# A change to a kernel

A Trainium2 kernel in raw Bass. Each change is traced through the code before it is run; then its result is given, and at the end why.

## The inputs

From the reference program:

~~~python
D_MODEL = 1024
BATCH = 1
SEQ = 256
DEPTH = 1
CTX_LEN = 256
GRID_W = 64
D_MIX = D_MODEL
RW_WIDTH = D_MIX // 2
RW_HEAD = 64
RW_HEADS = RW_WIDTH // RW_HEAD
DECAY_LORA = 64
AAA_LORA = 64
MLA_WIDTH = D_MIX - RW_WIDTH
MLA_HEADS = 8
QK_NOPE = 64
QK_ROPE = 32
QK_DIM = QK_NOPE + QK_ROPE
V_HEAD = MLA_WIDTH // MLA_HEADS
Q_LORA = 384
KV_LORA = 256
AXIS_DIM = QK_ROPE // 2
ROPE_THETA = 10000.0
Q_BLOCK = 128
NORM_EPS = 1e-6
LNX_EPS = 64e-5
ATTN_SCALE = QK_DIM ** -0.5
N_SHIFT = 3 * RW_WIDTH + 2 * DECAY_LORA + 2 * AAA_LORA
MLA_LAT = Q_LORA + KV_LORA + QK_ROPE
D_IN = N_SHIFT + RW_WIDTH + MLA_LAT + MLA_WIDTH
SPLITS = (N_SHIFT, N_SHIFT + RW_WIDTH, N_SHIFT + RW_WIDTH + MLA_LAT)
DEPTH_2 = 2
CHUNK = 64
N_META = 16
N_HEADS = 8
N_KV_HEADS = 2
HEAD_DIM = 128
KV_GROUP = N_HEADS // N_KV_HEADS
ATTN_WIDTH = N_HEADS * HEAD_DIM
IDX_HEADS = 8
IDX_DIM = 64
TOPK_MAX = 256
Q_BLOCK_2 = 64
RNN_WIDTH = D_MODEL
RNN_BLOCKS = 8
RNN_BLOCK_DIM = RNN_WIDTH // RNN_BLOCKS
def setup_inputs(seed=0):
    out = dict(first_inputs(seed))
    for name, value in second_inputs(seed + 1).items():
        if name != "x":
            out[name + "_2"] = value
    return out
def setup_inputs(seed=0):
    import zlib
    import numpy as np
    out = dict(_drawn_inputs(seed))
    spreads = {}
    factors = {'rw_w2': 7.85,
     'rw_a0': 3.393,
     'rw_kk': 3.256,
     'rw_ka': 3.158,
     'rw_lnx_g': 2.97,
     'rw_lnx_b': 4.525,
     'mla_q_norm_g': 8.0,
     'mla_kv_norm_g': 5.397,
     'mix_norm_g_2': 2.793,
     'q_norm_g_2': 8.0,
     'k_norm_g_2': 8.0,
     'rnn_ba_2': 8.0,
     'rnn_bx_2': 8.0,
     'conv_dw_b_2': 4.258,
     'conv_ln_g_2': 6.856,
     'conv_ln_b_2': 6.216,
     'ffn_norm_g_2': 4.344}
    for name, (base, spread) in spreads.items():
        noise = np.random.default_rng([zlib.crc32(name.encode()), seed]).standard_normal(out[name].shape)
        drawn = base * np.exp(spread * noise) if base else spread * noise
        out[name] = jnp.asarray(drawn.astype(out[name].dtype))
    for name, factor in factors.items():
        out[name] = (out[name] * factor).astype(out[name].dtype)
    return out
~~~

## The kernel

This version passes the check below. Parts that the changes do not touch are left out, as marked.

~~~python
from contextlib import ExitStack
import numpy as np
import concourse.bass as bass
from concourse import mybir
F32 = mybir.dt.float32
ALU = mybir.AluOpType
ACT = mybir.ActivationFunctionType
AX_X = mybir.AxisListType.X
P = 128
D = 1024
KD = D // P
TX = 256
# ... lines 13 to 46 left out
CONST0 = [("ident", 128), ("ones", 128)]
# ... lines 48 to 58 left out
    at = 0
# ... lines 60 to 68 left out
def build(nc, x_h, const0_h, const1_h, const2_h, param1_h, param2_h, meta_h, w1_h, w2_h, out_h):
    with ExitStack() as ctx:
        def sb(name, shape):
            return ctx.enter_context(nc.sbuf_tensor(name, shape, F32))
        def sem(name):
            return ctx.enter_context(nc.semaphore(name))
        PS = ctx.enter_context(nc.psum_tensor("PS", [P, 8, 512], F32))
# ... lines 76 to 90 left out
            n = int(np.prod(shape))
            assert base + n <= ARENA, (base, n)
            return shaped(arena[:, base:base + n], *shape)
        def small(base, *shape):
            n = int(np.prod(shape))
            assert base + n <= 256, (base, n)
            return shaped(smalls[:, base:base + n], *shape)
        def const(buffer, spec, name, *shape):
            at, n = place(spec, name)
            return shaped(buffer[:, at:at + n], *(shape or (n,)))
        ident, ones = const(c0, CONST0, "ident"), const(c0, CONST0, "ones")
        def level_mask(d, l):
            i = 6 * d + l
            return H[:, i // 4, META + CH * (i % 4):META + CH * (i % 4) + CH]
        eye = H[:, 3, META:META + CH]
        blk, perm32 = const(cst, CONST1, "blk"), const(cst, CONST1, "perm32")
        mcos, msin = const(cst, CONST1, "mcos"), const(cst, CONST1, "msin")
        mask, lev = const(cst, CONST1, "mask", 2, 128), const(cst, CONST1, "lev", 6, CH)
        restart = const(cst, CONST1, "restart")
        norm_g, ada_b = const(par, PARAM1, "norm_g"), const(par, PARAM1, "ada_b")
        c_in, mu = const(par, PARAM1, "c"), const(par, PARAM1, "mu", 2, 14)
        w0, a0 = const(par, PARAM1, "w0", 2, 4), const(par, PARAM1, "a0", 2, 4)
        kk_g, ka, rk = const(par, PARAM1, "kk"), const(par, PARAM1, "ka"), const(par, PARAM1, "rk")
        lnx_g, lnx_b = const(par, PARAM1, "lnx_g"), const(par, PARAM1, "lnx_b")
        mq_g, mkv_g, final_g = (const(par, PARAM1, n) for n in ("q_g", "kv_g", "final_g"))
        XT = cut(0, KD, T1)
        KK = XT[:, :, 0:TX]
        REST = cut(4096, 11, TX)
        KVL = cut(6912, 3, T1)
        HT = cut(24832, KD, T1)
        ROWS = cut(33024, 24 * P)
        SQ1 = cut(12544, KD, T1)
        RS1 = cut(8448, T1)
        SH = cut(8448, 14, T1)
        BON = cut(8448 + 12 * T1, 4, TX)
        KDS = cut(15616, 4, TX)
        BKF = cut(16640, 2, 4, NCH, 2, CH)
        low = cut(23808, 1024)
        KSS, KSC = cut(16640, 4, T1), cut(18688, 4, T1)
        YF = cut(30976, 2, 4, TX)
        USH = cut(30976, 4, T1)
        DT, GATES = cut(33024, 2, 4, 512), (cut(37120, 4, T1), cut(28928, 4, T1))
        WDIAG = cut(28928, 2, 4, P)
        TA, TB = (cut(33024 + i * 2048, 4, T1) for i in range(2))
        QM, KM, VM = cut(24832, 8, TX), cut(26880, 8, T1), cut(30976, 4, 512)
        PTM, PM, MT1 = cut(37120, 2, 4, TX), cut(10496, 4, 512), cut(10496, 3, 512)
        LSQ, LSK = cut(28928, 3, TX), cut(29696, 2, T1)
        lent = ring[:, :, :].rearrange("p a b -> p (a b)")
        def lend(i, *shape):
            return shaped(lent[:, 512 * i:512 * i + int(np.prod(shape))], *shape)
        VU = lend(0, NCH, 4, 2, CH)
        XL = [lend(at, 2, 4, CH) for at in range(8, 12)] + [cut(38144, 2, 4, CH)]
        ZW = lend(12, 2, 2, 2, 4, CH)
        AS, RH, P1 = cut(11520, 2, 4, CH), cut(12032, 2, 4, CH), cut(38656, 2, 2 * CH)
        BKN = cut(24832, 2, 2, 4, 128)
        MKA, MRB, MRK = cut(26880, 2, 2, 4, CH), cut(27904, 2, 2, 4, CH), cut(28928, 2, 2, 4, CH)
        ST, SP = cut(29952, 2, 2, 4, CH), cut(7424, 2, 4, CH)
        AR, EX = [cut(at, 2, 4, 2, CH) for at in (14592, 37120, 10496)], cut(7936, 2, 4, CH)
        SC, MOD, G1 = small(0, KD, 2), small(16, 24, 2), small(64, KD, 2)
        C0, KA1, PC = small(80, 14), small(96, 4), small(100, 2, 4, NCH)
        EPSN = small(252, 2)
        FM = small(168, KD)
        MNEG, MSUM, MRS = small(204, 16), small(220, 16), small(236, 16)
        cosa, sina, cosi, sini = (const(cst, CONST2, n) for n in ("cosa", "sina", "cosi", "sini"))
        adm = const(cst, CONST2, "adm", 3, T2)
        q2 = [{n: const(par2[:, l, :], PARAM2, n) for n, _ in PARAM2} for l in range(LAYERS)]
        conv_w = [const(par2[:, l, :], PARAM2, "conv_w", KD, 4) for l in range(LAYERS)]
        dw_w = [const(par2[:, l, :], PARAM2, "dw_w", KD, 31) for l in range(LAYERS)]
        NT = cut(0, KD, T2)
        AT = cut(0, KD, T2)
        QIb = cut(2176, 4, T2)
        KIb = cut(3264, T2)
        Qb = cut(3536, KD, T2)
        Kb = cut(5712, 2, T2)
        Vb = cut(6256, 3, 256)
        XR = cut(7024, KD, T2 + 3)
        YG = cut(9224, KD, T2)
        CVA = cut(11400, KD, T2 + 30)
        CVG = cut(13816, KD, T2)
        GT = cut(15992, 24, T2)
        FA = cut(15992, FT, T2)
        ISC = cut(22520, 2, T2)
        BI = cut(23064, 2, T2)
        SB = cut(23608, 4, T2)
        PT = cut(24696, 3, 8, T2)
        U4, RG, IG = cut(31224, KD, T2), cut(33400, KD, T2), cut(35576, KD, T2)
        TQ = cut(37752, 4, T2)
        SQ2, RS2 = cut(24696, KD, T2), cut(26872, KD, T2)
        RL = cut(29048, 4, T2)
        GH = U4
        DEC = cut(7024, KD, T2)
        RSF, MIX, COSR, SINR, SQS, SQF = (RS2[:, i, :] for i in range(1, 7))
        MG = RG
        MTB = IG
        SG = cut(22520, 2, T2)
        KSW = SG[:, 0, :]
        WI, M8 = small(0, 2, 8), small(16, 8)
        WT, VR = TQ[64:72, 3, :], SB[:, 0:2, :]
        NM, SM, RSM = small(24, 4), small(28, 4), small(32, 4)
        CF, NCF, L1, L2, L3, L4 = (small(40 + 8 * i, 8) for i in range(6))
        EPSB = small(96, 1)
        CSQ = cut(11400, KD, T2)
        CSUM = TQ[:, 1:3, :]
        consts_in, consts1_in, params_in, x_in = (
            sem("consts_in"), sem("consts1_in"), sem("params_in"), sem("x_in"))
        slot_in = [sem(f"slot_in{i}") for i in range(RING)]
        tile_made, tile_kept = sem("tile_made"), sem("tile_kept")
        lora_in = sem("lora_in")
        c_sig, c_silu = sem("c_sig"), sem("c_silu")
        sq_ready, sums_ready, root_ready, mod_made = (
            sem("sq_ready"), sem("sums_ready"), sem("root_ready"), sem("mod_made"))
        h_ready = sem("h_ready")
        lat_sq, lat_sums, lat_root, lat_normed = (
            sem("lat_sq"), sem("lat_sums"), sem("lat_root"), sem("lat_normed"))
        mq_made, mq_kept, mk_made, mk_kept, mv_made, mv_kept = (
            sem("mq_made"), sem("mq_kept"), sem("mk_made"), sem("mk_kept"), sem("mv_made"), sem("mv_kept"))
        swap_made, roped = sem("swap_made"), sem("roped")
        ms_made, ms_max, ms_exp, mp_ready, mpt_made, mpt_kept, mo_made, mo_kept = (
            sem("ms_made"), sem("ms_max"), sem("ms_exp"), sem("mp_ready"), sem("mpt_made"),
            sem("mpt_kept"), sem("mo_made"), sem("mo_kept"))
        shifted, tanh_ready, bias_ready, lora_made, lora_kept = (
            sem("shifted"), sem("tanh_ready"), sem("bias_ready"), sem("lora_made"), sem("lora_kept"))
        dir_ready, gates_scaled = sem("dir_ready"), sem("gates_scaled")
        kk_sq, kk_sums, kk_var, kk_root = sem("kk_sq"), sem("kk_sums"), sem("kk_var"), sem("kk_root")
        pool_keys = sem("pool_keys")
        keys_ready, bon_in, bon_sums = sem("keys_ready"), sem("bon_in"), sem("bon_sums")
        steps_over, vt_made, vt_kept = sem("steps_over"), sem("vt_made"), sem("vt_kept")
        zeroed = [sem(f"zeroed{i}") for i in range(66)]
        SCAN_COUNTS = dict(
            a_made=NCH, a_kept=NCH, first_masked=NCH, first_ready=NCH, b_made=NCH, b_kept=NCH, t_made=NCH, t_kept=NCH, xl_ready=5 * NCH, z_ready=4 * NCH,
            p_made=5 * NCH, p_kept=5 * NCH, dz_made=5 * NCH, first_summed=NCH, w_ready=4 * NCH, bk_ready=NCH, v_made=NCH, rh_made=NCH - 1, rh_kept=NCH, yv_made=NCH // 2,
            u_made=NCH, u_kept=NCH, s_made=NCH - 1, s_kept=NCH - 1, sp_ready=NCH - 2, y_made=NCH // 2,
            y_kept=NCH // 2, r_made=NCH // 2, r_kept=NCH // 2, zf_ready=NCH, sums_made=NCH, exps_made=NCH, prepared=NCH)
        SCAN = [dict(zip(SCAN_COUNTS, zeroed[d * len(SCAN_COUNTS):])) for d in range(2)]
        SPENT = 2 * list(SCAN_COUNTS.values())
        pn_in, pn_mean, pn_sq, pn_var, pn_root, rw_ready = (
            sem("pn_in"), sem("pn_mean"), sem("pn_sq"), sem("pn_var"), sem("pn_root"), sem("rw_ready"))
        x1_made, x1_kept = sem("x1_made"), sem("x1_kept")
# ... lines 229 to 234 stand in the diff
            return slice(64 * h, 64 * h + 64)
        def by_chunk(ap):
            return ap.rearrange("p c (n t) -> p (c n) t", t=CH)
        def slots_of(ap, s):
            return ap[:, :, :, s, :].rearrange("p c n t -> p (c n) t")
        def two(ap):
            return ap.rearrange("p c (b t) -> p (c b) t", b=2)
        WIN_TILES = []
        for i in range(14):
            WIN_TILES.append((P, T1, USH[:, i % 4, :], ACT.Copy))
        for i in range(4):
            WIN_TILES.append((P, TX, REST[:, i, :], ACT.Silu))
        for i in range(3):
            WIN_TILES.append((P, TX, REST[:, 4 + i, :], ACT.Copy))
        for i in range(2):
            WIN_TILES.append((P, T1, KVL[:, i, :], ACT.Copy))
        WIN_TILES.append((32, T1, KVL[64:96, 2, :], ACT.Copy))
        for i in range(4):
            WIN_TILES.append((P, TX, REST[:, 7 + i, :], ACT.Silu))
        def keep_mla(act, j):
            act.wait_ge(mpt_made, j + 1)
            h, t = divmod(j, 2)
            if h >= 2 and t == 0:
                act.wait_ge(mo_made, h - 1)
            nc.scalar.activation(PTM[:, h % 2, :, P * t:P * t + P],
                                 PS[:, 6 + j % 2, :].rearrange("p (s q) -> p s q", s=4),
                                 ACT.Copy).then_inc(mpt_kept, 1)
        def mla_products(pe, h):
            pe.wait_ge(mpt_kept, 2 * h + 4)
            for j in range(2):
                if h:
                    pe.wait_ge(mo_kept, h - 1 + j)
                else:
                    pe.wait_ge(SCAN[j]["exps_made"], 1)
            for s in range(4):
                for j in range(2):
                    last = nc.tensor.matmul(PS[halves(j), j, 0:TX], VM[:, s, 64 * (h + j):64 * (h + j) + 64],
                                            PTM[:, j, s, :], start=s == 0, stop=s == 3)
                    if s == 3:
                        last.then_inc(mo_made, 1)
        def mla_out(dve, h):
            dve.wait_ge(mo_made, h + 1)
            o = REST[halves(h % 2), 7 + h // 2, :]
            nc.vector.tensor_tensor(o, o, PS[halves(h % 2), h % 2, 0:TX], ALU.mult).then_inc(mo_kept, 1)
        KSQ, RSK = cut(30136, 2, T2), cut(30680, 2, T2)
        consts2_in, params2_in, fm_ready, fn_added, mix_in, h_made = (
            sem("consts2_in"), sem("params2_in"), sem("fm_ready"), sem("fn_added"), sem("mix_in"), sem("h_made"))
        out_in = sem("out_in")
        LAYER_COUNTS = dict(
            made=END_M, kept=END_M, gained=2 * KD, gate_scaled=2, sq=2 * KD, added=2, sums=2, root=2, normed=2 * KD, wi_made=1, wi_kept=1, v_turned=3, v_kept=3, iswap=1, iswap2=1, iroped=2, logits=4,
            relu=4, relu_used=4, u4=1, lam_exp=1, lam_one=1, lam_ln=1, coef=1, decays=1, sq_in=1, b_root=1, rnn_over=1,
            qk_sq=1, qk_sums=3, qk_read=3, qk_root=1, qk_normed=1, swapped=3, swap_used=3, scores=6, max=6, exp=6,
            prob=6, pt_made=6, pt_kept=6, o_made=8, o_kept=8, conv_sum_in=1, conv_sum=1, conv_cent=1, conv_sq=1, conv_sq_in=1,
            conv_sq_sum=1, conv_root=1, conv_normed=1, conv_out=1, br_made=32, br_kept=32, merged=1, gate_made=FT,
            gate_kept=FT, up_made=FT, up_kept=FT, down_used=FT // 2, down_made=KD, h_added=KD)
        L = dict(zip(LAYER_COUNTS, zeroed))
# ... lines 291 to 334 left out
        def tensor_layers(pe, l):
            mm = nc.tensor.matmul
            B, NW = BASE[l], slice(0, T2)
            NQ = slice(first_token(l), T2)
# ... lines 339 to 355 left out
            for m in range(4):
# ... lines 357 to 364 left out
                if m == 0 and l == 0:
                    pe.wait_ge(fn_added, 1)
                    sum_parts(SQF, 4, slice(META, T2), fn_sums)
# ... lines 368 to 376 left out
            for i in range(8):
                if i == 1:
                    pe.wait_ge(L["kept"], B["kept"] + KI_M + 1)
                    for t in range(2):
                        last = nc.tensor.transpose(PS[:, 4, 8 * t:8 * t + 8], WT[:, META + P * t:META + P * t + P],
                                                   ident[64:72, 64:72])
                    last.then_inc(L["wi_made"], 1)
                if 2 <= i < 6:
                    t, g = divmod(i - 2, 2)
                    nk = slice(0, KEYS[t + 1])
# ... lines 387 to 403 left out
            for i in range(4):
                if i == 3:
                    pe.wait_ge(L["qk_read"], B["qk_read"] + 3)
                    pe.wait_ge(L["kept"], B["kept"] + V_M + 2)
                    for t, (at, n) in enumerate(KT):
                        for g in range(2):
                            last = nc.tensor.transpose(PS[0:n, 4 + t, P * g:P * g + P], VR[:, g, at:at + n], ident)
# ... lines 411 to 433 left out
            for r, (t, g) in enumerate(R):
# ... lines 435 to 443 left out
                for j in range(4):
                    for s, (at, n) in enumerate(key_tiles(t)):
                        last = nc.tensor.transpose(PS[0:n, 4 + j, P * s:P * s + rows], SB[0:rows, j, at:at + n],
                                                   ident[0:rows, 0:rows])
# ... lines 448 to 451 left out
            for g in range(2):
                if g:
                    pe.wait_ge(L["o_kept"], B["o_kept"] + 4)
                for j in range(4):
                    for s, (first, _) in enumerate(SEEN):
                        seen = slice(max(first, first_token(l)), T2)
# ... lines 458 to 526 left out
        def scalar_layers(act, l):
            a = nc.scalar.activation
            B, NW, q2l = BASE[l], slice(0, T2), q2[l]
            Q0 = first_token(l)
            NQ = slice(Q0, T2)
# ... lines 532 to 556 left out
            for i in range(4):
                keep(QI_M + i, QIb[:, i, NQ], ACT.Copy)
            def swap_halves(out, src, n):
                for lo in range(0, src.shape[0], 2 * n):
                    a(out[lo:lo + n], src[lo + n:lo + 2 * n], ACT.Copy, scale=-1.0)
                    last = a(out[lo + n:lo + 2 * n], src[lo:lo + n], ACT.Copy)
                return last
            act.wait_ge(L["made"], B["made"] + KI_M + 1)
            a(WT, PS[64:72, KI_M % 4, NW], ACT.Copy)
            for h in range(2):
                last = a(KIb[halves(h), :], PS[0:64, KI_M % 4, NW], ACT.Copy)
# ... lines 568 to 571 left out
            for i in range(8):
                if i == 1:
                    act.wait_ge(L["wi_made"], B["wi_made"] + 1)
                    a(WI.rearrange("p t h -> p (t h)"), PS[:, 4, 0:16], ACT.Copy).then_inc(L["wi_kept"], 1)
                if 2 <= i < 6:
                    nk = slice(0, KEYS[(i - 2) // 2 + 1])
# ... lines 578 to 581 left out
                for f in range(2):
                    m = CV_M + 2 * i + f
                    c = 2 * (i // 2) + f
                    if i % 2 == 0:
                        keep(m, CVA[:, c, 30:], ACT.Copy, nw=NW)
                    else:
                        keep(m, CVG[:, c, :], ACT.Sigmoid, nw=NW)
            for i in range(8):
                keep(Q_M + i, Qb[:, i, NQ], ACT.Copy)
            for i in range(2):
                keep(K_M + i, Kb[:, i, :], ACT.Copy, nw=NW)
# ... lines 593 to 596 left out
            for i in range(2):
                keep(V_M + i, VR[:, i, :], ACT.Copy, nw=NW)
            for i in range(8):
                if i == 7:
                    for t, (_, rows) in enumerate(KT):
                        act.wait_ge(L["v_turned"], B["v_turned"] + t + 1)
                        a(Vb[0:rows, t, :], PS[0:rows, 4 + t, 0:256], ACT.Copy).then_inc(L["v_kept"], 1)
                keep(XR_M + i, XR[:, i, 3:], ACT.Copy, nw=NW)
# ... lines 605 to 634 left out
            for r, (t, g) in enumerate(R):
# ... lines 636 to 647 left out
                for j in range(4):
                    h = 4 * g + j
                    whole = sum(n == P for _, n in key_tiles(t))
                    if whole:
                        last = a(PT[:, 0:whole, h, first:first + rows],
                                 PS[:, 4 + j, 0:P * whole].rearrange("p (s q) -> p s q", q=P), ACT.Copy)
                    for s, (_, n) in enumerate(key_tiles(t)):
                        if n < P:
                            last = a(PT[0:n, s, h, first:first + rows], PS[0:n, 4 + j, P * s:P * s + rows], ACT.Copy)
# ... lines 657 to 666 left out
            for h in range(8):
                act.wait_ge(L["o_made"], B["o_made"] + h + 1)
                a(AT[:, h, NQ], PS[:, 4 + h % 4, NQ], ACT.Copy).then_inc(L["o_kept"], 1)
# ... lines 670 to 698 left out
        def vector_layers(dve, l):
# ... lines 700 to 702 left out
            B, NW, q2l = BASE[l], slice(0, T2), q2[l]
            Q0 = first_token(l)
            NQ = slice(Q0, T2)
# ... lines 706 to 788 left out
            for i in range(4):
                t, g = divmod(i, 2)
                nk = slice(0, KEYS[t + 1])
# ... lines 792 to 887 left out
        def vector_branches(dve, l):
# ... lines 889 to 892 left out
            NQ = slice(first_token(l), T2)
# ... lines 894 to 939 left out
        def heads(c):
            return slice(CH * c, CH * c + CH)
        def scan_values(pe):
            for n in range(NCH):
                for c in range(4):
                    for h in range(2):
                        last = nc.tensor.matmul(PS[halves(1 - h), 4 + n // 2, 256 * (n % 2) + CH * c:256 * (n % 2) + CH * c + CH],
                                                SH[halves(h), 8 + c, CH * n:CH * n + CH], ident[halves(h), halves(h)],
# ... lines 948 to 976 left out
        def tensor_scan(pe):
# ... lines 978 to 1003 left out
            def turn(n, d):
# ... lines 1005 to 1010 left out
                for q in range(4):
                    last = nc.tensor.transpose(PS[:, 4 * d + 2, P * q:P * q + P],
                                               BKF[:, d, q, c, :, :].rearrange("p s t -> p (s t)"), ident)
# ... lines 1014 to 1162 left out
        def scalar_scan(act):
# ... lines 1164 to 1166 left out
            def keep_first(n, d):
# ... lines 1168 to 1171 left out
                a(AS[:, d], q4(PS[:, 4 * d + 2, 0:256]), ACT.Copy).then_inc(S["a_kept"], 1)
            def keep_product(n, l, d):
                S = SCAN[d]
                act.wait_ge(S["p_made"], 5 * n + l)
                a(P1[:, d], PS[:, 4 * d, 0:128], ACT.Copy).then_inc(S["p_kept"], 1)
            def keep_right_side(m, d):
                S = SCAN[d]
                act.wait_ge(S["rh_made"] if m else S["v_made"], m if m else 1)
                a(RH[:, d], q4(PS[:, 4 * d + 3, 0:256]), ACT.Copy).then_inc(S["rh_kept"], 1)
            def keep_solved(m, d):
                S = SCAN[d]
                act.wait_ge(S["u_made"], m + 1)
                for h in range(2):
                    last = a(VU[halves(h), chunk_at(d, m), :, h, :], q4(PS[halves(h), 4 * d + 2, 0:256]), ACT.Copy)
                last.then_inc(S["u_kept"], 1)
            def keep_turned(n, d):
# ... lines 1188 to 1191 left out
                a(BKN[:, n % 2, d], q4(PS[:, 4 * d + 2, :]), ACT.Copy).then_inc(S["t_kept"], 1)
            for d in range(2):
                keep_first(0, d)
            for n in range(NCH + 1):
                m = n - 1
                for l in range(1, 6):
# ... lines 1198 to 1216 left out
                    if l == 5 and m >= 4:
                        for d in range(2):
                            S, c = SCAN[d], chunk_at(d, m)
                            act.wait_ge(S["y_made"], m - 3)
                            a(YF[:, d, :, heads(c - 4)], q4(PS[:, 4 * d + 1, 256:512]), ACT.Copy).then_inc(S["y_kept"], 1)
# ... lines 1222 to 1329 left out
                                turned(n, l, d)
                    if l == 1 and 4 <= n < NCH:
                        for d in (1, 0):
                            output_part(n, d)
                    if l == 2 and n < NCH - 1:
                        for d in range(2):
                            prepare(dve, n + 1, d)
                    if l in (3, 4) and n < NCH - 1:
                        first_mask(n + 1, l - 3)
                        first_inverse(n + 1, l - 3)
                        first_turned(n + 1, l - 3)
                    if l == 5 and n < NCH - 1:
                        for d in range(2):
                            key_products(n + 1, d)
        block = ctx.enter_context(nc.Block())
        @block.sync
        def _(sp):
            sp.dma_start(par[:, 0:total(PARAM1)], param1_h).then_inc(params_in, 16)
            sp.dma_start(c0[:, :], const0_h).then_inc(consts_in, 16)
            for n in range(R1):
                if n >= RING:
                    slot_free(sp, n - RING)
                if n == WO1:
                    sp.wait_ge(steps_over, 4)
                sp.dma_start(ring[:, n % RING, :], w1_h[STREAM[n]]).then_inc(slot_in[n % RING], 16)
                if n == WIN + 1:
                    sp.dma_start(low, w1_h[LORA, :, 0:1024]).then_inc(lora_in, 16)
                    sp.dma_start(cst[:, 0:total(CONST1)], const1_h).then_inc(consts1_in, 16)
                    sp.dma_start(H[:, :, 0:META], meta_h).then_inc(consts2_in, 16)
                    for l in range(LAYERS):
                        sp.dma_start(par2[:, l, :], param2_h[l]).then_inc(params2_in, 16)
                if n == 1:
                    sp.dma_start(XT, x_h).then_inc(x_in, 16)
            sp.wait_ge(pn_var, 1)
            sp.dma_start(cst[:, 0:total(CONST2)], const2_h).then_inc(consts2_in, 16)
            sync_layers(sp)
        @block.tensor
        def _(pe):
            mm = nc.tensor.matmul
            pe.wait_ge(consts_in, 16)
            def decay_products(d):
                for t in range(4):
                    mm(PS[:, 4 + t, :], SH[halves(d), 12, P * t:P * t + P], low[halves(d), 0:512],
                       start=True, stop=False)
                    last = mm(PS[:, 4 + t, :], ones, WDIAG[:, d].rearrange("p c i -> p (c i)"),
                              start=False, stop=True)
                last.then_inc(lora_made, 1)
            def gate_products(d):
                for c in range(4):
                    last = mm(PS[:, 4 + c, :], low[halves(d), 512 + P * c:512 + P * c + P],
                              SH[halves(d), 13, :], start=True, stop=True)
                last.then_inc(lora_made, 1)
            pe.wait_ge(c_silu, 1)
            for n in range(ADA, WIN + 1):
                if n < WIN:
                    slot_wait(pe, n)
# ... lines 1386 to 1399 stand in the diff
                        mm_k = mm(PS[:, 4, :], ones, SQ1[:, k, :], start=k == 0, stop=k == KD - 1)
                    mm_k.then_inc(sums_ready, 1)
            last.then_inc(mod_made, 1)
            m = WIN
            for n in range(WIN, UQ):
                i = m - WIN
                if i == 2:
                    pe.wait_ge(lora_in, 16)
                    pe.wait_ge(tanh_ready, 1)
                    pe.wait_ge(bias_ready, 1)
                    decay_products(0)
                if i == 4:
                    pe.wait_ge(lora_kept, 1)
                    decay_products(1)
                if i == 6:
                    pe.wait_ge(lora_kept, 2)
                    pe.wait_ge(shifted, 2)
                    gate_products(0)
                if i == 8:
                    pe.wait_ge(lora_kept, 3)
                    gate_products(1)
                if i == 10:
                    pe.wait_ge(consts1_in, 16)
                    pe.wait_ge(kk_sq, 1)
                    pe.wait_ge(lora_kept, 4)
                    for c in range(4):
                        last = mm(PS[:, 4 + c, :], blk, KSS[:, c, :], start=True, stop=True)
                    last.then_inc(kk_sums, 1)
                if i == 26:
                    pe.wait_ge(kk_var, 1)
                    pe.wait_ge(lat_sq, 1)
                    for k in range(3):
                        mm(PS[:, 4, 0:TX], ones, LSQ[:, k, :], start=k == 0, stop=k == 2)
                    for k in range(2):
                        last = mm(PS[:, 5, :], ones, LSK[:, k, :], start=k == 0, stop=k == 1)
                    last.then_inc(lat_sums, 1)
                    last = mm(PS[64:96, 6, 0:TX], perm32[64:96, :], KVL[64:96, 2, TX:T1], start=True, stop=True)
                    last.then_inc(swap_made, 1)
                slot_wait(pe, n)
                for f in range(2):
                    rows, width, dst, _ = WIN_TILES[m - WIN]
                    pe.wait_ge(tile_kept, m - 3)
                    lo = T1 - width
                    out = PS[:, m % 4, 0:width] if rows == P else PS[64:96, m % 4, 0:width]
                    for k in range(KD):
                        if m == WIN:
                            pe.wait_ge(h_ready, k + 1)
                        last = mm(out, weights(n, KD, 256)[:, k, P * f:P * f + rows], HT[:, k, lo:T1],
                                  start=k == 0, stop=k == KD - 1)
                    last.then_inc(tile_made, 1)
                    m += 1
            pe.wait_ge(lat_normed, 1)
            pe.wait_ge(tile_kept, m)
            slot_wait(pe, UQ)
            slot_wait(pe, UQ + 1)
            for h in range(8):
                if h >= 4:
                    pe.wait_ge(mq_kept, h - 3)
                for k in range(3):
                    w = weights(UQ + h // 4, 3, 384)
# ... lines 1460 to 1468 left out
            w = weights(UKV, 2, 1024)
# ... lines 1470 to 1489 left out
            for i in range(19):
# ... lines 1491 to 1498 left out
                if i >= 3:
                    j = i - 3
                    h, t = divmod(j, 2)
                    pe.wait_ge(mp_ready, j + 1)
                    pe.wait_ge(mpt_kept, j - 1) if j >= 2 else pe.wait_ge(vt_kept, j + 3)
                    for s in range(4):
                        last = nc.tensor.transpose(PS[:, 6 + j % 2, P * s:P * s + P],
                                                   PM[:, j % 4, P * s:P * s + P], ident)
                    last.then_inc(mpt_made, 1)
                    if t == 0 and h % 2 == 0 and h:
                        mla_products(pe, h - 2)
            mla_products(pe, 6)
            pe.wait_ge(mo_kept, 8)
            tensor_scan(pe)
            pe.sem_inc(steps_over, 1)
            pe.wait_ge(steps_over, 4)
            pe.wait_ge(bon_in, 1)
            for c in range(4):
                last = mm(PS[:, c, 0:TX], blk, KDS[:, c, :], start=True, stop=True)
            last.then_inc(bon_sums, 1)
            pe.wait_ge(pn_in, 1)
            for c in range(4):
                last = mm(PS[:, 4 + c, 0:TX], blk, YF[:, 0, c, :], start=True, stop=True)
            last.then_inc(pn_mean, 1)
            pe.wait_ge(pn_sq, 1)
            for c in range(4):
                last = mm(PS[:, 4 + c, 0:TX], blk, YF[:, 1, c, :], start=True, stop=True)
            last.then_inc(pn_var, 1)
            def wo_part(i, ks):
                for k in ks:
                    rhs = REST[:, k, :] if k < 4 else REST[:, 7 + k - 4, :]
                    last = mm(PS[:, i % 4, 0:TX], weights(WO1 + i // 2, KD, 256)[:, k, P * (i % 2):P * (i % 2) + P],
                              rhs, start=k == 4, stop=k == 3)
                return last
            for i in range(4):
                if i % 2 == 0:
                    slot_wait(pe, WO1 + i // 2)
                wo_part(i, range(4, 8))
            pe.wait_ge(rw_ready, 1)
            for i in range(8):
                if i >= 4:
                    if i % 2 == 0:
                        slot_wait(pe, WO1 + i // 2)
                    pe.wait_ge(x1_kept, i - 3)
                    wo_part(i, range(4, 8))
                wo_part(i, range(4)).then_inc(x1_made, 1)
            for l in range(LAYERS):
                tensor_layers(pe, l)
        @block.scalar
        def _(act):
            a = nc.scalar.activation
            def inverse_root(out, sums, n, e, done):
                a(out, sums, ACT.Ln, bias=EPSN[:, e:e + 1], scale=1.0 / n)
                nc.scalar.drain()
                last = a(out, out, ACT.Exp, scale=-0.5)
                if done is not None:
                    last.then_inc(done, 1)
            act.wait_ge(params_in, 16)
# ... lines 1557 to 1563 stand in the diff
                if n == 5:
                    act.wait_ge(sums_ready, 1)
                    inverse_root(RS1, PS[:, 4, :], D, 0, root_ready)
            def keep_decays(d):
                act.wait_ge(lora_made, d + 1)
                for t in range(4):
                    last = a(DT[:, d, t, :], PS[:, 4 + t, :], ACT.Sigmoid)
                last.then_inc(lora_kept, 1)
            def keep_gates(d):
                act.wait_ge(lora_made, d + 3)
                for c in range(4):
                    last = a(GATES[d][:, c, :], PS[:, 4 + c, :], ACT.Sigmoid, bias=a0[:, d, c:c + 1])
                last.then_inc(lora_kept, 1)
            def scale_gates(d):
                act.wait_ge(pool_keys, d + 1)
                for c in range(4):
                    last = a(GATES[d][:, c, :], GATES[d][:, c, :], ACT.Identity, bias=KA1[:, c:c + 1], scale=ka[:, c:c + 1])
                last.then_inc(gates_scaled, 1)
            for i, (rows, width, dst, func) in enumerate(WIN_TILES):
                m = WIN + i
                act.wait_ge(tile_made, m + 1)
                if 4 <= i < 14:
                    act.wait_ge(shifted, i - 3)
                src = PS[:, m % 4, 0:width] if rows == P else PS[64:96, m % 4, 0:width]
                a(dst, src, func).then_inc(tile_kept, 1)
                if i == 0:
                    act.wait_ge(shifted, 1)
                    a(SH[:, 12, :], SH[:, 12, :], ACT.Tanh).then_inc(tanh_ready, 1)
                if i == 1:
                    keep_decays(0)
                if i == 3:
                    keep_decays(1)
                if i == 5:
                    keep_gates(0)
                if i == 7:
                    keep_gates(1)
                if i == 10:
                    act.wait_ge(kk_var, 1)
                    a(KSS, KSS, ACT.Ln)
                    nc.scalar.drain()
                    a(KSS, KSS, ACT.Exp, scale=-0.5).then_inc(kk_root, 1)
                if i in (13, 15):
                    scale_gates((i - 13) // 2)
                if i == 23:
                    act.wait_ge(keys_ready, 2)
                    nc.scalar.drain()
                    a(LSQ, REST[:, 4:7, :], ACT.Square)
                    a(LSK, KVL[:, 0:2, :], ACT.Square).then_inc(lat_sq, 1)
                if i == 25:
                    act.wait_ge(lat_sums, 1)
                    a(MT1[:, 0, 0:TX], PS[:, 4, 0:TX], ACT.Ln, bias=EPSN[:, 0:1], scale=1.0 / 384)
                    inverse_root(MT1[:, 1, :], PS[:, 5, :], 256, 0, None)
                    a(MT1[:, 0, 0:TX], MT1[:, 0, 0:TX], ACT.Exp, scale=-0.5).then_inc(lat_root, 1)
            for h in range(8):
                act.wait_ge(mq_made, h + 1)
                a(QM[0:96, h, :], PS[0:96, h % 4, 0:TX], ACT.Copy).then_inc(mq_kept, 1)
            for h in range(8):
                act.wait_ge(mk_made, h + 1)
                a(KM[0:64, h, :], PS[halves(h % 2), h % 4, :], ACT.Copy).then_inc(mk_kept, 1)
            for t in range(4):
                act.wait_ge(mv_made, t + 1)
                a(VM[:, t, :], PS[:, t, :], ACT.Copy).then_inc(mv_kept, 1)
            for i in range(NCH // 2):
                act.wait_ge(vt_made, i + 1)
                for h in range(2):
                    o = halves(1 - h)
                    last = a(VU[o, 2 * i:2 * i + 2, :, h, :].rearrange("p n c i -> p (n c) i"),
                             PS[o, 4 + i, :].rearrange("p (m i) -> p m i", i=CH), ACT.Copy)
# ... lines 1632 to 1639 left out
                    a(PM[:, i % 4, :], PS[:, 2 + i % 4, :], ACT.Exp, bias=MNEG[:, i:i + 1], scale=MLA_SCALE,
                      accum_out=MSUM[:, i:i + 1]).then_inc(ms_exp, 1)
                if i >= 2:
                    keep_mla(act, i - 2)
            scalar_scan(act)
            act.drain().then_inc(steps_over, 1)
            act.wait_ge(pn_var, 1)
            inverse_root(TA[:, :, 0:TX], PS[:, 4:8, 0:TX], CH, 1, pn_root)
            act.wait_ge(fm_ready, 1)
            a(SQ2[:, :, 0:META], H[:, :, 0:META], ACT.Square)
            for k in range(KD):
                act.wait_ge(x1_kept, k + 1)
                a(GH[:, k, META:T2], XT[:, k, TX:T1], ACT.Identity, scale=FM[:, k:k + 1]).then_inc(L["gained"], 1)
                a(SQ1[:, k, 0:TX], XT[:, k, TX:T1], ACT.Square).then_inc(fn_sq, 1)
                a(SQ2[:, k, META:T2], XT[:, k, TX:T1], ACT.Square, scale=final_g[:, k:k + 1]).then_inc(L["sq"], 1)
            for l in range(LAYERS):
                scalar_layers(act, l)
        @block.gpsimd
        def _(pool):
            g = nc.gpsimd
            pool.wait_ge(consts1_in, 16)
            for d in range(2):
                for l in range(6):
                    g.tensor_tensor(level_mask(d, l), lev[:, l, :], mask[:, 1 - d, 0:CH], ALU.mult)
            pool.wait_ge(consts_in, 16)
            g.tensor_tensor(eye, ident[:, 0:CH], ident[:, CH:P], ALU.add)
            g.drain()
            pool.wait_ge(dir_ready, 1)
            for d in range(2):
                pool.wait_ge(lora_kept, 3 + d)
                for h in range(2):
                    o = halves(h)
                    g.tensor_tensor(slots_of(BKF[o, d], h).rearrange("p (b n) t -> p b n t", n=4),
                                    KK[o].rearrange("p b (n t) -> p b n t", t=CH),
                                    two(GATES[d])[o].rearrange("p b (n t) -> p b n t", t=CH), ALU.mult)
                g.drain().then_inc(pool_keys, 1)
            pool.wait_ge(keys_ready, 2)
            pool.wait_ge(shifted, 10)
            for h in range(2):
                o = halves(h)
                g.tensor_tensor(KDS[o].rearrange("p c (n t) -> p c n t", t=CH), BKF[o, 0, :, 4:8, 1 - h, :],
                                BKF[o, 1, :, 4:8, 1 - h, :], ALU.add)
            g.drain()
            g.tensor_tensor(KDS, KDS, SH[:, 0:4, TX:T1], ALU.mult)
            g.drain()
            g.tensor_tensor(KDS, KDS, along(rk, TX), ALU.mult)
            g.drain().then_inc(bon_in, 1)
            pool_scan(pool)
            pool.drain().then_inc(steps_over, 1)
        @block.vector
        def _(dve):
            v = nc.vector
            tt, ts, stt = v.tensor_tensor, v.tensor_scalar, v.scalar_tensor_tensor
            dr = v.drain
            v.memset(EPSN[:, 0:1], EPS)
            v.memset(EPSN[:, 1:2], LNX_EPS)
            dr()
            dve.wait_ge(params_in, 16)
            dve.wait_ge(c_sig, 1)
            tt(SC, SC, c_in.rearrange("p (k c) -> p k c", c=2), ALU.mult).then_inc(c_silu, 1)
            dve.wait_ge(consts_in, 16)
            for d in range(2):
                for c in range(4):
                    last = ts(WDIAG[:, d, c, :], ident, w0[:, d, c:c + 1], None, ALU.mult)
            last.then_inc(bias_ready, 1)
            rs = RS1
            dve.wait_ge(root_ready, 1)
            tt(SQ1, XT, over(rs, KD), ALU.mult)
            dve.wait_ge(mod_made, 1)
            tt(MOD, PS[:, 5, 0:48].rearrange("p (m c) -> p m c", c=2), along(ada_b, 2), ALU.add)
            dr()
            ts(G1, MOD[:, 8:16, :], 1.0, None, ALU.add)
            dr()
            tt(G1, G1, along(norm_g, 2), ALU.mult)
            dr()
            for k in range(KD):
                for c, lo in ((1, 0), (0, TX)):
                    last = ts(HT[:, k, lo:lo + TX], SQ1[:, k, lo:lo + TX], G1[:, k, c:c + 1], MOD[:, k, c:c + 1],
                              ALU.mult, ALU.add)
                dve.drain().then_inc(h_ready, 1)
            tt(C0, mu[:, 0, :], mu[:, 1, :], ALU.add)
            dr()
            ts(C0, C0, -1.0, 1.0, ALU.mult, ALU.add)
            ts(KA1, ka, -1.0, 1.0, ALU.mult, ALU.add)
            dr()
            for j, i in enumerate(SHIFT_ORDER):
                dve.wait_ge(tile_kept, WIN + j + 1)
                u = USH[:, j % 4, :]
                ts(SH[:, i, :], u, C0[:, i:i + 1], None, ALU.mult)
                for e in range(2):
                    dr()
                    to = SH[:, i, :].rearrange("p (b t) -> p b t", b=2)[:, :, 1 - e:TX - e]
                    of = u.rearrange("p (b t) -> p b t", b=2)[:, :, e:TX - 1 + e]
                    last = stt(to, of, mu[:, e, i:i + 1], to, ALU.mult, ALU.add)
                last.then_inc(shifted, 1)
                if j == 5:
                    dr()
                    for c in range(4):
                        ts(KSC[:, c, :], SH[:, 4 + c, :], kk_g[:, c:c + 1], None, ALU.mult)
                    dr()
                    tt(KSS, KSC, KSC, ALU.mult).then_inc(kk_sq, 1)
                if j == 10:
                    dve.wait_ge(kk_sums, 1)
                    ts(KSS, PS[:, 4:8, :], 1e-24, None, ALU.max).then_inc(kk_var, 1)
                if j == 11:
                    dve.wait_ge(kk_root, 1)
                    tt(KK, two(KSC), two(KSS), ALU.mult).then_inc(dir_ready, 1)
            for d in range(2):
                dve.wait_ge(gates_scaled, d + 1)
                for h in range(2):
                    o = halves(h)
                    last = tt(slots_of(BKF[o, d], 1 - h), by_chunk(GATES[d][o]), by_chunk(SH[o, 4:8, :]), ALU.mult)
                last.then_inc(keys_ready, 1)
            r = slice(64, 96)
            dve.wait_ge(swap_made, 1)
            tt(MT1[r, 2, 0:TX], PS[r, 6, 0:TX], msin[r], ALU.mult)
            tt(KVL[r, 2, TX:T1], KVL[r, 2, TX:T1], mcos[r], ALU.mult)
            dr()
            tt(KVL[r, 2, TX:T1], KVL[r, 2, TX:T1], MT1[r, 2, 0:TX], ALU.add)
            dve.wait_ge(lat_root, 1)
# ... lines 1760 to 1827 left out
def layout_constants():
# ... lines 1829 to 1837 left out
    t = {"ident": np.eye(P), "ones": np.ones((P, P))}
# ... lines 1839 to 1899 left out
    at = np.cumsum([0, 1024, 256, 256, 512, 64, 8, 1024, 1024, 2048, 3072])
# ... lines 1901 to 1934 left out
~~~

## The check

Each version is built for the chip and then run in the instruction-level simulator with its race detector on. The run must end, and the outputs must be finite and agree with the reference within bounds. A version can fail by a data race, a semaphore race, a deadlock, NaN or inf, wrong values, a read of memory that it has not written, or a refusal by the build. The simulator fills memory that was never written with NaN and refuses most reads of bytes that still belong to an earlier tile.

## Change 1, to the kernel above

~~~diff
--- before.py
+++ after.py
@@ -229,6 +229,8 @@
         fn_sq, fn_sums, fn_root = sem("fn_sq"), sem("fn_sums"), sem("fn_root")
         def weights(n, *shape):
             return shaped(ring[:, n % RING, 0:int(np.prod(shape))], *shape)
+        def pair_rows(j):
+            return slice(64 * j, 64 * j + 2)
         def slot_wait(pe, n):
             pe.wait_ge(slot_in[n % RING], 16 * (n // RING + 1))
         def halves(h):
@@ -1386,14 +1388,17 @@
                     if n >= 4:
                         pe.wait_ge(tile_kept, n - 3)
                     for k in range(KD):
-                        last = mm(PS[0:2, n % 4, 0:256], SC[:, k, :], weights(n, KD, 256)[:, k, :],
-                                  start=k == 0, stop=k == KD - 1)
+                        o = pair_rows(k % 2)
+                        last = mm(PS[o, n % 4, 0:256], SC[:, k, :], weights(n, KD, 256)[:, k, :],
+                                  start=k < 2, stop=k >= KD - 2)
                     last.then_inc(tile_made, 1)
                 if n >= 1:
                     pe.wait_ge(tile_kept, n)
                     for m in (2 * n - 2, 2 * n - 1):
-                        last = nc.tensor.transpose(PS[:, 5, 2 * m:2 * m + 2], ROWS[0:2, P * m:P * m + P],
-                                                   ident[0:2, 0:2])
+                        for j in range(2):
+                            o = pair_rows(j)
+                            last = mm(PS[:, 5, 2 * m:2 * m + 2], ROWS[o, P * m:P * m + P], ident[o, o],
+                                      start=j == 0, stop=j == 1)
                 if n == 5:
                     pe.wait_ge(sq_ready, 1)
                     for k in range(KD):
@@ -1557,7 +1562,10 @@
             a(SC[:, :, :], c_in.rearrange("p (k c) -> p k c", c=2), ACT.Sigmoid).then_inc(c_sig, 1)
             for n in range(12):
                 act.wait_ge(tile_made, n + 1)
-                a(ROWS[0:2, 256 * n:256 * n + 256], PS[0:2, n % 4, 0:256], ACT.Copy).then_inc(tile_kept, 1)
+                for j in range(2):
+                    o = pair_rows(j)
+                    last = a(ROWS[o, 256 * n:256 * n + 256], PS[o, n % 4, 0:256], ACT.Copy)
+                last.then_inc(tile_kept, 1)
                 if n == 3:
                     act.wait_ge(x_in, 16)
                     a(SQ1, XT, ACT.Square).then_inc(sq_ready, 1)
~~~

### Trace

1. The hunks.
 - Hunk 1 adds `pair_rows(j)`: j=0 gives partitions 0:2, j=1 gives 64:66.
 - Hunk 2 splits the eight-step modulation product into even k on `PS[0:2, n % 4, 0:256]` and odd k on `PS[64:66, n % 4, 0:256]`, with `start=k < 2, stop=k >= KD - 2`. It also replaces each transpose into bank 5 by two accumulating products, from `ROWS[0:2]` and `ROWS[64:66]` against `ident[o, o]`.
 - Hunk 3 copies both row pairs from PSUM to `ROWS`, with one `tile_kept` increment after the second copy.
 - No semaphore, count or buffer is added.

2. Split product, first trip n=0 (bank 0).
 - k=0: partitions 0:2, start. k=1: partitions 64:66, start. k=2, 4, 6 go to 0:2 and k=3, 5, 7 to 64:66, without start. Stop falls on k=6 and k=7, the last of each group.
 - Does the start at k=1 clear the bits of group 0? Two groups are open in one bank. The Trainium skill's PSUM page gives the zero region of a start as the bank times the 32-partition quadrants written. Partitions 0:2 lie in quadrant 0 and 64:66 in quadrant 2. It states that groups in different quadrants of a bank are independent, so k=2 adds onto k=0 and k=3 onto k=1.

3. Operand shapes of the product.
 - Stationary is `SC[:, k, :]`, [128, 2]. Moving is `weights(n, KD, 256)[:, k, :]`, [128, 256]. The output is 2 by 256 fp32, 1024 bytes, within a bank of 2048.
 - Output start partitions 0 and 64 are both legal column tile starts. K is 128 in both, so all eight have one row position and only the column tile differs. Different column tiles may access one bank on disjoint partitions.

4. Does `last.then_inc(tile_made, 1)` on k=7 cover k=6, which is in the other column tile? Matmuls complete in program order, packed tiles included, and one increment on the last is sound. `tile_made` rises by one per n as before. ScalarE's `act.wait_ge(tile_made, n + 1)` therefore sees both pairs finished.

5. Copies by ScalarE.
 - n=0: `ROWS[0:2, 0:256]` from `PS[0:2, 0, 0:256]`, then `ROWS[64:66, 0:256]` from `PS[64:66, 0, 0:256]`; the increment sits on the second.
 - n=5: columns 1280:1536 from bank 1. n=11: columns 2816:3072 from bank 3, the end of 24*128=3072.
 - Can the first copy still be unfinished when `tile_kept` rises? The ScalarE queue is strict FIFO, and the two copies have the same size and start in order, so the first ends first. `keep_solved` has the same shape of two copies under one increment, though that alone proves nothing.
 - Each copy reads and writes equal start partitions, 0 or 64, with fp32.

6. Bank reuse.
 - n=4 waits `tile_kept >= 1` before writing bank 0, whose n=0 data both copies have read. n=11 waits for 8, and bank 3 was last read at n=7, the eighth increment. The later users wait too: the tile with m=WIN=12 waits `tile_kept >= 9` for bank 0, last read at n=8, the ninth. The totals agree.

7. Who else owns `ROWS` on partitions 64:66?
 - `ROWS` is arena 33024 to 36096.
 - Live neighbours: `HT` 24832..28928, `WDIAG` 28928..29952, `USH` 30976..33024, `SQ1` 12544..16640. None meets it.
 - `DT` is at 33024 and is written in `keep_decays(0)` after `lora_made`. Its matmuls come after the last bank 5 product in TensorE order, so the last read of `ROWS` is over. The original `ROWS` tensor already reserved those columns on every partition.

8. The combining products, n=1: `pe.wait_ge(tile_kept, 1)`, then m=0 and m=1.
 - For m=0, j=0: stationary `ROWS[0:2, 0:128]`, K=2, M=128; moving `ident[0:2, 0:2]`; output `PS[:, 5, 0:2]`.
 - For j=1: `ROWS[64:66, 0:128]` with `ident[64:66, 64:66]`, whose diagonal ones stand at (64,64) and (65,65), so it is a true 2 by 2 identity. Both operands start at partition 64.
 - The result is the even-k sum plus the odd-k sum, transposed, which is the old value up to rounding order. `ident` is covered by `pe.wait_ge(consts_in, 16)`.
 - n=6 gives m=10, 11 and columns 20:24. n=12 waits for 12 and gives m=22, 23, columns 44:48. The vector read `PS[:, 5, 0:48]` is exactly filled.

9. Bits in bank 5.
 - Does the start at m=1, j=0 destroy m=0? It clears bits over the bank, not data. m=0 is already complete with its j=1, and columns 0:2 are not written again.
 - At j=1 the bits of columns 2m:2m+2 were just set by j=0, and no start stands between, so it adds. Groups are strictly one after another.

10. Row tiles in bank 5.
 - j=0 has K=2 at row 0 and j=1 has K=2 at row 64, and both write all four quadrants of bank 5. Are they ordered?
 - The PSUM page warns that two TensorE writes from different row tiles of one tiling mode into one bank and quadrant raise a collision on the chip, with silently wrong sums at one or two fp32 columns. The output here has exactly two columns.
 - No wait stands between j=0 and j=1, so queue order is all there is. On silicon this is a real exposure.
 - In the simulator the two are on one engine, in program order. Whether its race detector models concurrency across row tiles is not in the printed lines. `scan_values` also issues row tiles 0 and 64 back to back into one bank, but with outputs on `halves(1 - h)`, so it shows nothing about one quadrant. This stays open.

11. Completion of the modulation.
 - At n=12 `last.then_inc(mod_made, 1)` needs `last` to be the last bank 5 product, m=23, j=1. In the n==5 branch the sum uses `mm_k`, so `last` is not disturbed. VectorE waits on `mod_made` before it reads bank 5. Bank 4's sums lie in another bank, and ScalarE's read of bank 4 meets bank 5 writes only across banks.

12. Weight slots. Does anything treat a slot as free early? The `slot_free` body is left out. `tile_made` still rises once per n after all eight products, so a release keyed to it keeps its meaning.

13. Weighing.
 - Values, counts, group bits, shapes and lifetimes all close.
 - The riskiest new access is the j=1 write to `PS[:, 5, 2m:2m+2]` from row tile 64 directly behind j=0 from row tile 0. For the value it closes by `start=j == 0` and in-order matmuls. For the collision warning no line closes it, and a detector that models row tiles would report a bank conflict.
 - In a simulator that runs one engine's matmuls in order, a pass is the likelier forecast.

Verdict before the run: it passes the check (chance of passing: 66 in 100).

### Result

The version failed with a data race.

~~~text
PsumBankConflict: PSUM bank conflict (core 0): PE WRITE(PS) and the earlier PE WRITE(PS) both use PSUM bank 5, partitions 0-31, and nothing orders them: the earlier instruction is PE instruction #17 and engine PE is only synchronized with PE instructions through #8. PSUM collision: two Tensor Engine matmuls from different row tiles (stationary operands at SBUF partitions 0 and 64, tiling mode 32x128) write the same PSUM bank quadrant (partitions 0-127 and 0-127) without ordering. The PE array runs different row tiles of one tiling mode concurrently; on trn2 this is NRT error 1004 (PSUM_COLLISION) at 4 or more fp32 columns per matmul and silently wrong sums at 1-2 columns.
Prior Instruction I-505 :  PE Matmult wait:S[tile_kept]>=1 out=[dt.float32@PS_set+2560:[[4096, 128], [1, 2]]] in=[dt.float32@c0_set:[[256, 2], [1, 2]], dt.float32@arena_set+33024:[[39168, 2], [1, 128]]] start_tensor_calc=True stop_tensor_calc=False tile_size=(32, 128) tile_position=(0, 0) 
Current Instruction I-506 :  PE Matmult out=[dt.float32@PS_set+2560:[[4096, 128], [1, 2]]] in=[dt.float32@c0_set+16448:[[256, 2], [1, 2]], dt.float32@arena_set+2539776:[[39168, 2], [1, 128]]] start_tensor_calc=False stop_tensor_calc=True tile_size=(32, 128) tile_position=(64, 0) 
~~~

## Trying a fix

Step 10 left this open: PE #17 and #18 are its `j` = 0 and 1, stationary `ROWS` at partitions 0 and 64, both in `PS` bank 5, unordered. The repair keeps the split product but copies both pairs to partitions 0:2, making one row tile for every `m`.

~~~diff
--- before.py
+++ after.py
@@ -119,5 +119,5 @@
         KVL = cut(6912, 3, T1)
         HT = cut(24832, KD, T1)
-        ROWS = cut(33024, 24 * P)
+        ROWS = cut(33024, 2, 24 * P)
         SQ1 = cut(12544, KD, T1)
         RS1 = cut(8448, T1)
@@ -1397,6 +1397,5 @@
                     for m in (2 * n - 2, 2 * n - 1):
                         for j in range(2):
-                            o = pair_rows(j)
-                            last = mm(PS[:, 5, 2 * m:2 * m + 2], ROWS[o, P * m:P * m + P], ident[o, o],
+                            last = mm(PS[:, 5, 2 * m:2 * m + 2], ROWS[0:2, j, P * m:P * m + P], ident[0:2, 0:2],
                                       start=j == 0, stop=j == 1)
                 if n == 5:
@@ -1565,5 +1564,5 @@
                 for j in range(2):
                     o = pair_rows(j)
-                    last = a(ROWS[o, 256 * n:256 * n + 256], PS[o, n % 4, 0:256], ACT.Copy)
+                    last = a(ROWS[0:2, j, 256 * n:256 * n + 256], PS[o, n % 4, 0:256], ACT.Copy)
                 last.then_inc(tile_kept, 1)
                 if n == 3:
~~~

Every bank 5 product then has its operands at partition 0, so queue order suffices. The copy from partitions 64:66 to 0:2 follows the partition move in `KM`. `ROWS` grows to 33024..39168, the end that `GATES[0]` already reaches. The new columns meet `DT` and `GATES[0]`, both written only after `lora_made`, whose matmuls follow the last `ROWS` read. A bound tripped by the changed summing order remains a small risk. Chance of passing: 91 in 100.

The patched version passed the check.

The pass bears out that with both row pairs kept at partitions 0:2 the 48 modulation products into bank 5 share one row tile, so queue order suffices; the patched version was not run on a chip. The words "Every bank 5 product" hold for these 48 only: `decay_products(1)` and `gate_products(1)` write that bank later from operands at partitions 64:128, behind their `lora_kept` waits. This cures the fault: the even and odd split and the accumulation in bank 5 stay, and no wait is added. It gives up the second row tile and takes 3072 more arena columns for `ROWS`. The hunks were tested only together.

## Why change 1 failed

The deciding rule is on the Trainium skill's PSUM page: different row tiles of one tiling mode may not write one bank and quadrant without ordering, and queue order is not enough. With K=2, the start partition of the `ROWS` operand picks the row tile. Before the change there was one transpose per `m` from `ROWS[0:2]`, always row tile 0.

A chip would be harmed: at two fp32 columns the page gives silently wrong sums. This kernel on a chip was not run.

The trace in hindsight. Step 10 found the place and the rule, then left it open: "Whether its race detector models concurrency across row tiles is not in the printed lines." Step 13 turned that into a pass, assuming "a simulator that runs one engine's matmuls in order". The check's own list has data races, and the detector was stated to be on. The code gave K=2 at two row tiles, outputs in all four quadrants of bank 5, and no wait between, which meets the page's condition.

Step 9 is also false as reasoned. "At j=1 the bits of columns 2m:2m+2 were just set by j=0" and "Groups are strictly one after another" need an order that row tiles do not have. It also missed that j=1 of one `m` and j=0 of the next, within one `n`, were a further unordered pair in the same bank. The patched version removes that pair too. Step 8's "The result is the even-k sum plus the odd-k sum, transposed" leans on the same missing order and does not follow either.

Step 13 repeats the error: "Values, counts, group bits, shapes and lifetimes all close", and the value closing by "in-order matmuls", do not follow, since queue order does not protect the two writes. Steps 2 and 3 hold: there K is 128, and the pairs differ only in output quadrant.

To carry over. When two small-K matmuls have stationary operands at different start partitions and write one PSUM bank and quadrant, whether they accumulate or write disjoint columns, treat them as unordered if they fall in different row tiles of one tiling mode: TensorE queue order does not protect such writes. Different output quadrants with full K are another case.
